# A change to a kernel

A Trainium2 kernel in Tile for eight cores. Each change is traced through the code before it is run; then its result is given, and at the end why.

## The inputs

From the reference program:

~~~python
D_MODEL = 1024
BATCH = 1
SEQ = 256
DEPTH = 2
GLA_HEADS = 4
GLA_KEY = D_MODEL // 2
GLA_VAL = D_MODEL
GLA_DK = GLA_KEY // GLA_HEADS
GLA_DV = GLA_VAL // GLA_HEADS
GLA_GATE_RANK = 16
GLA_TAU = 16.0
GLA_CHUNK = 64
GLA_SPLITS = (GLA_KEY, GLA_KEY, GLA_VAL, GLA_VAL, GLA_GATE_RANK)
GLA_COLS = 2 * GLA_KEY + 2 * GLA_VAL + GLA_GATE_RANK
RWKV_DIM = D_MODEL // 2
RWKV_HEAD = 64
RWKV_HEADS = RWKV_DIM // RWKV_HEAD
RWKV_DECAY_RANK = 64
RWKV_A_RANK = 64
RWKV_G_RANK = 128
RWKV_SPLITS = (RWKV_DIM, RWKV_DECAY_RANK, RWKV_DIM, RWKV_DIM, RWKV_A_RANK, RWKV_G_RANK)
RWKV_COLS = 3 * RWKV_DIM + RWKV_DECAY_RANK + RWKV_A_RANK + RWKV_G_RANK
RWKV_LN_EPS = 64e-5
N_IN = GLA_COLS + RWKV_COLS + 2 * D_MODEL
FFN_DIM = ((8 * D_MODEL // 3 + 255) // 256) * 256
N_EXPERTS = 8
MOE_TOP_K = 2
MOE_FFN = 7 * D_MODEL // 2
N_DENSE = (DEPTH + 1) // 2
N_MOE = DEPTH // 2
NORM_EPS = 1e-6
kernel_name = 'hybrid_gla_rwkv7_moe_adaln'
~~~

The reference program's inputs, by name, type and shape, before any split over the cores:

~~~text
x: bfloat16 [1, 256, 1024]
c: bfloat16 [1, 1024]
w_ada: bfloat16 [2, 1024, 6144]
b_ada: bfloat16 [2, 6144]
ln1_g: bfloat16 [2, 1024]
ln2_g: bfloat16 [2, 1024]
w_in: bfloat16 [2, 1024, 6928]
gla_alpha_up: bfloat16 [2, 16, 512]
gla_alpha_b: bfloat16 [2, 512]
gla_norm_g: bfloat16 [2, 1024]
gla_w_o: bfloat16 [2, 1024, 1024]
rwkv_mu: bfloat16 [2, 1792]
rwkv_w0: bfloat16 [2, 512]
rwkv_w2: bfloat16 [2, 64, 512]
rwkv_a0: bfloat16 [2, 512]
rwkv_a2: bfloat16 [2, 64, 512]
rwkv_g2: bfloat16 [2, 128, 512]
rwkv_k_k: bfloat16 [2, 512]
rwkv_k_a: bfloat16 [2, 512]
rwkv_r_k: bfloat16 [2, 8, 64]
rwkv_lnx_g: bfloat16 [2, 512]
rwkv_lnx_b: bfloat16 [2, 512]
rwkv_w_o: bfloat16 [2, 512, 1024]
w_out: bfloat16 [2, 1024, 1024]
ffn_w1: bfloat16 [1, 1024, 2816]
ffn_w3: bfloat16 [1, 1024, 2816]
ffn_w2: bfloat16 [1, 2816, 1024]
moe_router: bfloat16 [1, 1024, 8]
moe_w1: bfloat16 [1, 8, 1024, 3584]
moe_w3: bfloat16 [1, 8, 1024, 3584]
moe_w2: bfloat16 [1, 8, 3584, 1024]
lnf_g: bfloat16 [1024]
~~~

## The kernel

This version passes the check below. Parts that the changes do not touch are left out, as marked.

~~~python
import math
from concourse import mybir, bass
from concourse.masks import make_identity
from concourse.kernels.custom_comms import mesh
A = mybir.AluOpType
F = mybir.ActivationFunctionType
BF = mybir.dt.bfloat16
F32 = mybir.dt.float32
HF = mybir.dt.float16
X = mybir.AxisListType.X
# ... lines 11 to 17 stand in the diff
    for n in ("ln1_g", "ln2_g", "gla_norm_g", "rwkv_w0", "rwkv_a0", "rwkv_k_k", "rwkv_k_a", "rwkv_lnx_g", "rwkv_lnx_b"):
        s[n] = (None, ALL)
    for n in ("rwkv_w2", "rwkv_a2", "rwkv_g2", "gla_w_o", "rwkv_w_o", "w_out", "ffn_w1", "ffn_w3", "ffn_w2"):
        s[n] = (None, None, ALL)
    s["x"] = (None, None, ALL)
# ... lines 23 to 30 left out
def kernel(tc, ins, outs):
    nc = tc.nc
    V, S, P, D, Q = nc.vector, nc.scalar, nc.gpsimd, nc.sync, nc.tensor
# ... lines 34 to 38 left out
    cst = tc.sbuf_pool(name="cst", bufs=1)
    wts = tc.sbuf_pool(name="wts", bufs=1)
    act = tc.sbuf_pool(name="act", bufs=1)
    psp = tc.psum_pool(name="psp", bufs=1)
    with cst as cst, wts as wts, act as act, psp as psp:
        cnt = [0]
# ... lines 45 to 51 stand in the diff
        def at(shape, dt, name, bufs=1, cls=CLS):
            n = math.prod(shape[1:]) * (4 if dt == F32 else 2)
            cnt[0] += 1
            for lim, tag, b in cls:
                if n <= lim:
                    return (act if cls is CLS else mix[0]).tile(shape, dt, name=f"{name}_{cnt[0]}", tag=tag, bufs=b)
# ... lines 58 to 61 left out
        with tc.manual_schedule(engines={mybir.EngineType.Activation, mybir.EngineType.PE, mybir.EngineType.Pool}):
            ident = cst.tile([128, 128], BF, name="ident")
            make_identity(nc, ident[:])
# ... lines 65 to 69 left out
            V.tensor_copy(identf[:], ident[:])
            ones_b = cst.tile([128, 128], BF, name="ones_b")
            V.memset(ones_b[:], 1.0)
            zb = cst.tile([128, 128], BF, name="zb")
            V.memset(zb[:], 0.0)
# ... lines 75 to 79 left out
            V.tensor_tensor(out=cen[:], in0=ident[:64, :64], in1=c64[:], op=A.subtract)
# ... lines 81 to 85 left out
            eps6 = cst.tile([128, 1], F32, name="eps6")
            eps5 = cst.tile([128, 1], F32, name="eps5")
            epsl = cst.tile([128, 1], F32, name="epsl")
            iota = cst.tile([128, 256], F32, name="iota")
# ... lines 90 to 96 left out
            V.memset(eps6[:], 1e-6)
            V.memset(eps5[:], 1e-5)
            V.memset(epsl[:], 64e-5 / 4096.0)
            def late_consts():
                for m, op, cm, st in ((mstr, A.is_gt, -1, 1), (minc, A.is_ge, -1, 1), (mlow, A.is_gt, 1, -1)):
                    P.memset(m[:], 1.0)
                    P.affine_select(out=m[:], in_=m[:], pattern=[[0, 2], [st, 128]], compare_op=op, fill=0.0, base=0, channel_multiplier=cm)
# ... lines 104 to 108 left out
                P.iota(iota[:], [[1, 256]], base=0, channel_multiplier=0, allow_small_or_imprecise_dtypes=True)
# ... lines 110 to 115 left out
            def after(x, y, sync=True):
                c = mybir.DependencyClass.Sync if sync else mybir.DependencyClass.NoSync
                tc.add_manual_dep(x.ins, y.ins.name, mybir.DependencyInfo(c, mybir.DependencyReason.DATA), reason="order")
# ... lines 119 to 125 left out
            def vload(g, name, src, n, w=128, c0=0, new=True, eng=None):
# ... lines 127 to 130 left out
                (eng or P).dma_start(out=vrs[g][r:r + n, c0:c0 + w], in_=src)
            def bada(g, l, q, eng):
                vload(g, f"bada{l}", ins["b_ada"][l].rearrange("(s c) -> s c", s=6)[:, bass.ds(q * 128, 128)], 6, eng=eng)
            S.preload_act_table_set("exp_and_others")
# ... lines 135 to 140 left out
            for nm, parts in MU:
                c0 = 0
                for i, (o, dyn, w) in enumerate(parts):
                    sl = bass.ds(ppid * 64 + o, w) if dyn else slice(o, o + w)
                    vload(1, "mu" + nm, ins["rwkv_mu"][:, sl], 2, w, c0, i == 0)
                    c0 += w
            for nm in ("k_k", "w0", "a0"):
                vload(1, nm, ins["rwkv_" + nm][:, :], 2, 64)
            def late_q():
                def add(name, src, w):
# ... lines 151 to 153 left out
                    queue.append(lambda: (vrs[3][r:r + 2, 0:w], src))
                for nm in ("k_a", "lnx_g", "lnx_b"):
                    add(nm, ins["rwkv_" + nm][:, :], 64)
# ... lines 157 to 162 left out
            rtb = cst.tile([128, 8], BF, name="rtb")
            queue = []
            issued = []
            def pump(n, gate=None, depth=4):
                for _ in range(min(n, len(queue))):
                    dst, src = queue.pop(0)()
                    i = D.dma_start(out=dst, in_=src)
                    if issued:
                        after(i, issued[-1], False)
                    if gate is not None:
                        after(i, gate)
                        gate = None
                    if len(issued) >= depth and dst.free_size() > 128:
                        after(i, issued[-depth])
                    issued.append(i)
            wada = [None, None]
            ada_r = {}
            def ada_q(ss):
                def mk(s_):
                    def f():
                        if wada[0] is None:
                            wada[0] = wts.tile([128, 8, 2, 128], BF, name="wada0", tag="moe", bufs=NM)
# ... lines 185 to 187 left out
            def ada_block_q(l, i, base, n):
                def mk(h):
                    def f():
                        if (l, i) not in ada_r:
                            ada_r[l, i] = wts.tile([128, 8, 128 * n], BF, name=f"wadr{l}{i}", tag="moe", bufs=NM)
# ... lines 193 to 195 left out
            def small_q():
                queue.append(lambda: (vrs[2][0:6, :], ins["b_ada"][1].rearrange("(s c) -> s c", s=6)[:, bass.ds(spid * 128, 128)]))
                queue.append(lambda: (vrs[2][6:7, :], ins["lnf_g"][:].unsqueeze(0)))
                queue.append(lambda: (rtb[:], ins["moe_router"][0]))
            win = [None, None]
            WCOL = {"k": (64, 3088 + 576, 64, 64), "r": (0, 3088, 64, 64), "wd": (192, 3088 + 512, 0, 64), "v": (128, 3088 + 1088, 64, 64),
                    "ad": (384, 3088 + 1600, 0, 64), "gd": (256, 3088 + 1664, 0, 128), "pa": (448, 3072, 0, 16),
                    "q": (512, 0, -128, 128), "kg": (640, 512, -128, 128), "vg": (768, 1024, 128, 128), "pg": (896, 2048, 128, 128),
                    "ga": (1024, 4880, 128, 128), "gb": (1152, 5904, 128, 128)}
            WA = ("k", "r", "wd", "v", "ad", "pa", "gd")
            WB = ("ga", "gb", "pg", "vg", "kg", "q")
            def win_q(l, names):
                def mk(nm, h):
                    def f():
                        if win[l] is None:
                            win[l] = wts.tile([128, 8, 1280], BF, name=f"win{l}", tag="win")
                        d0, s0, mul, w = WCOL[nm]
# ... lines 213 to 216 left out
                for nm in names:
                    queue.extend([mk(nm, 0), mk(nm, 1)] if l == 1 and WCOL[nm][3] == 128 else [mk(nm, None)])
            lw = [{}, {}]
            LW = {"w2": ([64, 64], lambda l: ins["rwkv_w2"][l]), "a2": ([64, 64], lambda l: ins["rwkv_a2"][l]),
                  "g2": ([128, 64], lambda l: ins["rwkv_g2"][l]), "aup": ([16, 128], lambda l: ins["gla_alpha_up"][l]),
                  "wo": ([128, 8, 128], lambda l: ins["gla_w_o"][l].rearrange("(p k) c -> p k c", k=8)),
                  "rwo": ([128, 4, 128], lambda l: ins["rwkv_w_o"][l].rearrange("(p k) c -> p k c", k=4)),
                  "wout": ([128, 8, 128], lambda l: ins["w_out"][l].rearrange("(p k) c -> p k c", k=8))}
            def lw_q(l, names):
# ... lines 226 to 232 stand in the diff
            MT = [(0, 128), (128, 128), (256, 96)]
            fw = {}
            def ffn_q():
                def one(nm):
                    def f(h):
                        def g():
                            if nm not in fw:
                                fw[nm] = wts.tile([128, 8, 352], BF, name="f" + nm, tag="moe", bufs=NM)
                            return fw[nm][:, 4 * h:4 * h + 4, :], ins["ffn_" + nm][0].rearrange("(k p) c -> p k c", p=128)[:, 4 * h:4 * h + 4, :]
                        return g
                    return [f(0), f(1)]
                def two(j, m0, M):
                    def f():
                        if "w2" not in fw:
                            fw["w2"] = wts.tile([128, 3, 8, 128], BF, name="fw2", tag="moe", bufs=NM)
# ... lines 248 to 251 left out
            mox, nmox = [None], [0]
            MSUB = 4
            def moe_src(n, fc, i):
                k0, kn = i * 8 // MSUB, 8 // MSUB
                if n == "w2":
                    src = ins["moe_w2"][0, 0][fc * 512:(fc + 1) * 512, :].rearrange("(f p) c -> p f c", p=128)
                    return slice(k0 // 2, (k0 + kn) // 2), src[:, k0 // 2:(k0 + kn) // 2, :]
                return slice(k0, k0 + kn), ins["moe_" + n][0, 0].rearrange("(k p) c -> p k c", p=128)[:, k0:k0 + kn, fc * 512:(fc + 1) * 512]
# ... lines 260 to 267 stand in the diff
                    def f():
                        if (n, fc) not in mw:
                            if fc == 2 and n != "w1":
                                t = wts.tile([128, 2, 8, 512], BF, name="mwin", tag="win")
                                mw["w3", fc], mw["w2", fc] = t[:, 0, :, :], t[:, 1, :, :].rearrange("p k c -> p (k c)").rearrange("p (f c) -> p f c", f=4)
                            else:
                                mw[n, fc] = moe_tile(n, fc)[:]
                        sl, src = moe_src(n, fc, i)
                        return mw[n, fc][:, sl, :], src
                    return f
                for n in ("w1", "w3", "w2"):
                    queue.extend(mk(n, i) for i in range(MSUB))
# ... lines 280 to 284 left out
            FREE = len(queue)
# ... lines 286 to 288 left out
            lw_q(0, ("wo", "rwo", "wout"))
# ... lines 290 to 296 left out
            N1 = len(queue) - FREE - N0 - N0W
            ada_block_q(1, 1, 384, 3)
            win_q(1, WB)
            N2 = len(queue) - FREE - N0 - N0W - N1
            lw_q(1, ("wo", "rwo", "wout"))
            N4 = 3 + 2 * MSUB
            N3 = 7 * MSUB
            for fc in range(7):
                moe_q(fc)
            pump(FREE)
            tabs = {}
            def columns(g):
                n = nrow[g]
                pv = ps()
                Q.matmul(pv[:, 0:n], lhsT=vrs[g][:n, :], rhs=ident[:n, :n], start=True, stop=True)
# ... lines 312 to 326 left out
            for t in range(2):
                Q.matmul(pxt[:, t * 128:(t + 1) * 128], lhsT=xtok[:, t, :], rhs=ident[:], start=True, stop=True)
# ... lines 329 to 333 left out
            S.activation(out=cth[:], in_=tabs[0]["vec"][:, 0:8], func=F.Tanh, scale=0.5)
            cact = cst.tile([128, 8], HF, name="cact")
            V.scalar_tensor_tensor(out=cact[:], in0=cth[:], scalar=1.0, in1=tabs[0]["hlf"][:, 0:8], op0=A.add, op1=A.mult)
            mod = cst.tile([128, 2, 6], F32, name="mod")
            def adaln_first():
                for s_ in (1, 0):
# ... lines 340 to 342 left out
                    V.tensor_scalar(out=mod[:, 0, s_:s_ + 1], in0=pm[:, 0:1], scalar1=vc("bada0", s_), scalar2=None, op0=A.add)
            def adaln_rest(l):
# ... lines 345 to 353 left out
                allgather(moA[:], mo[:], "R p f -> S p R f")
                g, r = row[f"bada{l}"]
                mv = moA[:].rearrange("p r s -> p (r s)").rearrange("p (s b) -> p s b", b=8)[:, :, bass.ds(vpid, 1)].rearrange("p s o -> p (s o)")
                V.tensor_tensor(out=mod[:, l, s0:6], in0=mv, in1=tabs[g]["vec"][:, r + s0:r + 6], op=A.add)
            gp = cst.tile([128, 4], F32, name="gp")
            gh = cst.tile([128, 4], F32, name="gh")
            def gains(l, i):
                s_, nm = ((1, "ln1"), (4, "ln2"))[i]
                V.scalar_tensor_tensor(out=gp[:, 2 * l + i:2 * l + i + 1], in0=mod[:, l, s_:s_ + 1], scalar=1.0, in1=vc(nm, l), op0=A.add, op1=A.mult)
            def gate_half(l):
                V.tensor_scalar(out=gh[:, 2 * l:2 * l + 1], in0=mod[:, l, 2:3], scalar1=0.5, scalar2=None, op0=A.mult)
            LN_SET, EXP_SET = "natural_log_exp_and_others", "exp_and_others"
            def allgather(dst, src, pat, sizes=None, stream=None):
                mesh.tile_mesh_allgather_device(tc, dst, src, pat, sizes, replica_groups=G8, stream=stream)
            NW = 19
            def rstd(xT, nm, nw=NW):
                sq = at([128, 256], BF, "sq", 2)
                S.activation(out=sq[:], in_=xT[:], func=F.Square)
                S.preload_act_table_set(LN_SET)
                p1 = ps()
                Q.matmul(p1[0:1, 0:256], lhsT=ones_b[:, 0:1], rhs=sq[:], start=True, stop=True)
# ... lines 375 to 377 left out
                allgather(ss8[:], ss[:], "R p f -> S (R p) f")
                warm(6)
                p2 = ps()
                Q.matmul(p2[:, 0:256], lhsT=k8[:], rhs=ss8[:], start=True, stop=True)
                warm(nw)
                lg = at([128, 256], F32, "lnms", 2)
                S.activation(out=lg[:], in_=p2[:, 0:256], func=F.Ln, bias=eps6[:, 0:1])
                rs = at([128, 256], F32, "rs", 2)
                S.activation(out=rs[:], in_=lg[:], func=F.Exp, scale=-0.5)
# ... lines 387 to 390 left out
            def normed(l, which, nw=NW):
                i = 2 * l + which
                rs = rstd(xT_cur[0], f"{l}{which}", nw)
                xg = at([128, 256], F32, "xg", 2)
                P.tensor_scalar(out=xg[:], in0=xT_cur[0][:], scalar1=gp[:, i:i + 1], scalar2=None, op0=A.mult)
                xs = at([128, 256], F32, "xs", 2)
                V.tensor_tensor(out=xs[:], in0=xg[:], in1=rs[:], op=A.mult)
                hm = at([128, 256], HF, "hm", 2)
                sh = mod[:, l, 3 * which:3 * which + 1]
                V.tensor_scalar(out=hm[:], in0=xs[:], scalar1=sh, scalar2=None, op0=A.add)
                return xs, hm, sh
            xT_cur = [xT]
            wz = cst.tile([128, 256], BF, name="wz")
            V.memset(wz[:], 0.0)
            def warm(n):
                p = ps()
                for _ in range(n):
                    Q.matmul(p[:, 0:256], lhsT=ident[:], rhs=wz[:], start=True, stop=True)
            ts = lambda j: slice(j * 128, (j + 1) * 128)
            def halves(t):
                return t.rearrange("p (j t) -> p j t", j=2)
            def chunks(t):
                return t.rearrange("p (c t) -> p c t", t=64)
            def mixer(l):
                w, d = win[l], lw[l]
                _, hm, _ = normed(l, 0)
                h = hT[0]
                allgather(h[:, :, H0:H0 + 256], hm[:], "R p f -> S p R f")
                S.preload_act_table_set(EXP_SET)
# ... lines 420 to 432 left out
                def shift_tmp(p, nm, M):
                    t = mt([128, 256], F32, "shtmp")
                    S.activation(out=t[:M], in_=p[:M, 1:257], func=F.Identity, scale=vc("mu" + nm, l, M, "omv"))
                    return t
                def shifted(o, p, t, nm, a, b):
                    V.scalar_tensor_tensor(out=o, in0=p[a:b, 0:256], scalar=vc("mu" + nm, l, b, "vec", a), in1=t[a:b, :], op0=A.mult, op1=A.add)
                p_rk, first = proj(0, 128)
                pump(N0 if l == 0 else N3, first)
# ... lines 441 to 446 left out
                S.activation(out=sqk[:], in_=kT[:], func=F.Square, scale=vc("k_k", l, 64))
# ... lines 448 to 455 left out
                if l == 0:
                    columns(3)
                    for i in range(2):
                        V.tensor_scalar(out=rkb[i][:], in0=ones_b[:64, :64], scalar1=vc("r_k", i, 64), scalar2=None, op0=A.mult)
                p_ad, _ = proj(384, 80)
                t3 = shift_tmp(p_ad, "ad", 64)
                p_gab = ps("pg")
                gproj(p_gab, 0, 1024)
                warm(3)
                pss = ps()
                for j in range(2):
                    Q.matmul(pss[:, j:j + 1], lhsT=sqk[:, ts(j)], rhs=ones_b[:64, 0:1], start=True, stop=True)
# ... lines 468 to 475 left out
                S.activation(out=thw[:], in_=pz[:64, 0:256], func=F.Tanh, scale=0.5, bias=vc("w0", l, 64, "hlf"))
# ... lines 477 to 486 left out
                S.activation(out=tha[:], in_=pza[:64, 0:256], func=F.Tanh, scale=0.5, bias=vc("a0", l, 64, "hlf"))
                pab = gt([16, 256], HF, "pab")
                S.activation(out=pab[:], in_=p_ad[64:80, 1:257], func=F.Copy)
# ... lines 490 to 492 left out
                S.activation(out=Lam, in_=chunks(cl[:]), func=F.Exp, scale=-KAP)
                iLam = mt([64, 256], F32, "iLam")
                S.activation(out=iLam[:], in_=cl[:], func=F.Exp, scale=KAP)
                V.tensor_tensor(out=dgi[:], in0=identf[:].unsqueeze(1).to_broadcast([128, 2, 128]),
                                in1=inv[:].unsqueeze(2).to_broadcast([128, 2, 128]), op=A.mult)
# ... lines 498 to 521 left out
                pz2 = ps("pg")
                Q.matmul(pz2[:, 0:256], lhsT=d["aup"][:], rhs=pab[:], start=True, stop=True)
                azb = gt([128, 256], F32, "azb")
                S.activation(out=azb[:], in_=pz2[:, 0:256], func=F.Abs, bias=vc("alb", l))
                p_g = ps("pg")
# ... lines 527 to 533 left out
                V.tensor_tensor(out=Y[:], in0=halves(pA[:, 0:256]), in1=mstr[:], op=A.mult)
# ... lines 535 to 559 left out
                def g1():
                    V.scalar_tensor_tensor(out=sil[:], in0=thp[:], scalar=1.0, in1=p_g[:, 0:256], op0=A.add, op1=A.mult)
                    lz = gt([128, 256], F32, "lz")
                    S.activation(out=lz[:], in_=ez[:], func=F.Ln, bias=1.0)
# ... lines 564 to 568 left out
                def g2():
                    eb = gt([128, 256], F32, "eb")
                    S.activation(out=eb[:], in_=G["bc"][:], func=F.Exp, scale=1.0 / 16.0)
                    ieb = gt([128, 256], F32, "ieb")
                    S.activation(out=ieb[:], in_=G["bc"][:], func=F.Exp, scale=-1.0 / 16.0)
# ... lines 574 to 576 left out
                    ebl = chunks(eb[:])[:, :, 63:64].to_broadcast([128, 4, 64])
# ... lines 578 to 581 left out
                def g3():
                    pat = ps("pg")
# ... lines 584 to 586 left out
                    V.tensor_tensor(out=att[:], in0=halves(pat[:, 0:256]), in1=minc[:], op=A.mult)
                    pvk = ps("pg")
                    for j in range(2):
                        Q.matmul(pvk[:, ts(j)], lhsT=vgT[:, ts(j)], rhs=ident[:], start=True, stop=True)
                    for j in range(2):
                        Q.matmul(pvk[:, 256 + j * 128:384 + j * 128], lhsT=G["kd"][:, ts(j)], rhs=ident[:], start=True, stop=True)
                    vk = gt([128, 4, 128], HF, "vk")
                    S.activation(out=vk[:].rearrange("p a t -> p (a t)"), in_=pvk[:], func=F.Copy)
                    G.update(att=att, vk=vk)
                def g4(n):
                    vk = G["vk"]
                    if n == 0:
                        G["pkv"] = [ps("pg"), ps("pg")]
# ... lines 600 to 610 left out
                    S.activation(out=gb[:], in_=gn[:], func=F.Copy)
                    G[n + 1] = gb
                def g5():
                    sqo = gt([128, 256], BF, "sqo")
                    pO = ps("pg")
# ... lines 616 to 622 left out
                def g5b():
                    pO, sqo = G["pO"], G["sqo"]
                    S.activation(out=sqo[:], in_=pO[:, 0:256], func=F.Square)
                    po1 = ps("pg")
                    Q.matmul(po1[0:1, 0:256], lhsT=ones_b[:, 0:1], rhs=sqo[:], start=True, stop=True)
# ... lines 628 to 630 left out
                    allgather(sso8[:], sso[:], "R p f -> S (R p) f")
# ... lines 632 to 634 left out
                def g6():
                    warm(12)
                    po2 = ps("pg")
                    Q.matmul(po2[:, 0:256], lhsT=sel8[:], rhs=G["sso8"][:], start=True, stop=True)
                    lno = gt([128, 256], F32, "lno")
                    S.activation(out=lno[:], in_=po2[:, 0:256], func=F.Ln, bias=eps5[:, 0:1])
                    rso = gt([128, 256], F32, "rso")
                    S.activation(out=rso[:], in_=lno[:], func=F.Exp, scale=-0.5)
# ... lines 643 to 645 left out
                    allgather(uaA[:], ua[:], "R (q k) t -> S (R q) k t", {"q": 16})
                    G["uaA"] = uaA
                LamL = Lam[:, :, 63:64].to_broadcast([64, 4, 64])
# ... lines 649 to 652 left out
                E = {}
                def e1():
# ... lines 655 to 657 left out
                    S.activation(out=E["gT"][:], in_=pg_[:64, 0:256], func=F.Copy)
                    pbk = ps()
                    for j in range(2):
                        Q.matmul(pbk[:, j * 128:j * 128 + 64], lhsT=bbar[:, ts(j)], rhs=ident[:64, :64], start=True, stop=True)
                        Q.matmul(pbk[:, j * 128 + 64:j * 128 + 128], lhsT=kbar[:, ts(j)], rhs=ident[:64, :64], start=True, stop=True)
                    BK = mt([128, 2, 2, 64], HF, "BK")
                    S.activation(out=BK[:].rearrange("p j a t -> p (j a t)"), in_=pbk[:, 0:256], func=F.Copy)
                    E["BK"] = BK
                def e2():
# ... lines 667 to 671 left out
                    V.tensor_tensor(out=E["RbT"][:], in0=halves(pA2[:, 0:256]), in1=minc[:], op=A.mult)
                    E["RkT"] = mt([128, 2, 128], HF, "RkT")
                    V.tensor_tensor(out=E["RkT"][:], in0=halves(pA2[:, 256:512]), in1=minc[:], op=A.mult)
# ... lines 675 to 681 left out
                def e0():
                    V.tensor_tensor(out=AkT[:], in0=halves(pK[:, 0:256]), in1=mstr[:], op=A.mult)
                    pR = ps()
                    for j in range(2):
                        Q.matmul(pR[:, j * 128:j * 128 + 64], lhsT=AR[:, j, 0, :], rhs=ident[:64, :64], start=True, stop=True)
                        Q.matmul(pR[:, j * 128 + 64:j * 128 + 128], lhsT=AkT[:, j, :], rhs=Vc[:, j, :], start=True, stop=True)
                    R = mt([128, 256], HF, "R")
                    S.activation(out=R[:], in_=pR[:, 0:256], func=F.Copy)
                    E["R"] = R
                def e6():
                    S.activation(out=thg[:], in_=gdT[:], func=F.Tanh, scale=0.5)
                    S.activation(out=thp[:], in_=p_g[:, 0:256], func=F.Tanh, scale=0.5)
                    S.preload_act_table_set(LN_SET)
                    P.tensor_scalar(out=sg[:], in0=thg[:], scalar1=0.5, scalar2=0.5, op0=A.mult, op1=A.add)
                def e7():
                    S.activation(out=vgT[:], in_=p_g[:, 256:512], func=F.Copy)
                    if l == 0:
                        pump(N0W)
# ... lines 700 to 705 left out
                def square(i):
# ... lines 707 to 714 left out
                    S.activation(out=Yn[:].rearrange("p j t -> p (j t)"), in_=pq[:, 256:512], func=F.Copy)
# ... lines 716 to 719 left out
                def apply(i):
                    pr_ = ps()
                    for j in range(2):
                        Q.matmul(pr_[:, ts(j)], lhsT=YX[i][0][:, j, :], rhs=E["R"][:, ts(j)], start=True, stop=True)
                    Rn = mt([128, 256], HF, "R")
                    V.tensor_tensor(out=Rn[:], in0=pr_[:, 0:256], in1=E["R"][:], op=A.add)
                    E["R"] = Rn
                square(0)
                warm(2)
                p_kq = G["p_kq"] = ps("pg")
# ... lines 730 to 735 left out
                warm(3)
# ... lines 737 to 742 left out
                warm(3)
# ... lines 744 to 747 left out
                warm(3)
# ... lines 749 to 753 left out
                warm(3)
# ... lines 755 to 760 left out
                warm(3)
                g3()
                apply(5)
                R = E["R"]
                Rv = R[:].rearrange("p (j a t) -> p j a t", j=2, a=2)
# ... lines 766 to 780 left out
                S.activation(out=Sb[1][:], in_=pH[0][:64, 0:64], func=F.Copy)
                Gm = mt([64, 2, 64], HF, "Gm")
                Hs = mt([64, 2, 64], F32, "Hs")
                for n in (1, 2):
# ... lines 785 to 787 left out
                    S.activation(out=Hs[:, n - 1, :], in_=pH[n % 2][:64, o:o + 64], func=F.Copy)
# ... lines 789 to 792 left out
                V.tensor_tensor(out=Qm[:], in0=halves(pQ[:64, 0:256]), in1=AR[:, :, 1, :], op=A.add)
# ... lines 794 to 809 left out
                S.activation(out=sqy[:], in_=pY[:64, 0:256], func=F.Square)
# ... lines 811 to 813 left out
                S.activation(out=lnv[:], in_=pvr[:64, 0:256], func=F.Ln, bias=epsl[:64, 0:1])
                rsd = mt([64, 256], F32, "rsd")
                S.activation(out=rsd[:], in_=lnv[:], func=F.Exp, scale=-0.5)
                y1 = mt([64, 256], F32, "y1")
                V.scalar_tensor_tensor(out=y1[:], in0=pY[:64, 0:256], scalar=vc("lnx_g", l, 64), in1=rsd[:], op0=A.mult, op1=A.mult)
                y2 = mt([64, 256], F32, "y2")
                V.tensor_tensor(out=y2[:], in0=y1[:], in1=E["bl"][:], op=A.add)
                ub = mt([64, 256], HF, "ub")
                V.tensor_tensor(out=ub[:], in0=y2[:], in1=E["gT"][:], op=A.mult)
                ubA = at([128, 4, 256], HF, "ubA")
# ... lines 824 to 830 stand in the diff
                mb = mt([128, 256], F32, "mb")
                V.scalar_tensor_tensor(out=mb[:], in0=tgb[:], scalar=1.0, in1=pyb[:, 0:256], op0=A.add, op1=A.mult)
                warm(13)
                pya = ps()
                for k in range(8):
                    Q.matmul(pya[:, 0:256], lhsT=d["wo"][:, k, :], rhs=uaA[:, k, :], start=k == 0, stop=k == 7)
# ... lines 837 to 841 left out
                allgather(mgA[:], mg[:], "R (q k) t -> S (R q) k t", {"q": 16})
                warm(24)
                pxo = ps()
                for k in range(8):
                    Q.matmul(pxo[:, 0:256], lhsT=d["wout"][:, k, :], rhs=mgA[:, k, :], start=k == 0, stop=k == 7)
# ... lines 847 to 852 stand in the diff
                allgather(h[:, :, H0:H0 + 256], hm[:], "R p f -> S p R f")
                S.preload_act_table_set(EXP_SET)
                acs = []
                first = None
                for j, (m0, M) in enumerate(MT):
                    p1, p3 = ps(), ps()
                    for pp, nm in ((p1, "w1"), (p3, "w3")):
                        for k in range(8):
                            i = Q.matmul(pp[:M, 0:256], lhsT=fw[nm][:, k, m0:m0 + M], rhs=h[:, k, H0:H0 + 256], start=k == 0, stop=k == 7)
                            first = first or i
                    if j == 0:
                        pump(N2, None, 2)
                    th = at([128, 256], F32, "fth", 2)
                    S.activation(out=th[:M], in_=p1[:M, 0:256], func=F.Tanh, scale=0.5)
                    u = at([128, 256], F32, "fu", 2)
                    V.scalar_tensor_tensor(out=u[:M], in0=th[:M], scalar=1.0, in1=p1[:M, 0:256], op0=A.add, op1=A.mult)
                    a = at([128, 256], HF, "fa", 3)
                    V.scalar_tensor_tensor(out=a[:M], in0=p3[:M, 0:256], scalar=0.5, in1=u[:M], op0=A.mult, op1=A.mult)
                    aA = at([128, 8, 256], HF, f"faA{j}")
                    allgather(aA[:M], a[:M], "R p f -> S p R f", None, "b" if j == 1 else None)
# ... lines 873 to 881 stand in the diff
                for j, (m0, M) in enumerate(MT):
                    for k in range(8):
                        Q.matmul(p[:, 0:256], lhsT=fw["w2"][:M, j, k, :], rhs=acs[j][:M, k, :], start=j == 0 and k == 0, stop=j == 2 and k == 7)
                xn = at([128, 256], F32, "xT", 2)
                V.scalar_tensor_tensor(out=xn[:], in0=p[:, 0:256], scalar=mod[:, l, 5:6], in1=xT_cur[0][:], op0=A.mult, op1=A.add)
# ... lines 887 to 921 stand in the diff
                m1 = mx[:, :, 0:1].rearrange("p t o -> p (t o)")
                m2 = mx[:, :, 1:2].rearrange("p t o -> p (t o)")
                dd = at([128, 2, 2], F32, "dd")
                V.tensor_tensor(out=dd[:, 0, :], in0=m2, in1=m1, op=A.subtract)
                V.tensor_tensor(out=dd[:, 1, :], in0=le[:], in1=m1, op=A.subtract)
                sel = at([128, 2], F32, "sel")
                V.tensor_tensor(out=sel[:], in0=le[:], in1=m2, op=A.is_ge)
                selb = at([128, 2], BF, "selb")
                V.tensor_copy(selb[:], sel[:])
                pp0, pp1 = ps("pg"), ps("pg")
                Q.matmul(pp0[:, 0:1], lhsT=ustr[:], rhs=selb[:, 0:1], start=True, stop=True)
                Q.matmul(pp1[:, 0:1], lhsT=ones_b[:], rhs=selb[:, 0:1], start=True, stop=False)
                Q.matmul(pp1[:, 0:1], lhsT=ustr[:], rhs=selb[:, 1:2], start=False, stop=True)
                pos = at([128, 2], F32, "pos")
                V.tensor_copy(pos[:, 0:1], pp0[:, 0:1])
                V.tensor_copy(pos[:, 1:2], pp1[:, 0:1])
                pc = ps("pg")
                for t in range(2):
                    Q.matmul(pc[0:1, 0:1], lhsT=selb[:, t:t + 1], rhs=ones_b[:, 0:1], start=t == 0, stop=t == 1)
                cn = at([1, 1], mybir.dt.int32, "cn")
                V.tensor_scalar(out=cn[:], in0=pc[0:1, 0:1], scalar1=1.0, scalar2=float(W), op0=A.max, op1=A.min)
# ... lines 943 to 953 stand in the diff
                V.tensor_scalar(out=den[:], in0=ee[:, 0, :], scalar1=1.0, scalar2=None, op0=A.add)
                V.reciprocal(out=den[:], in_=den[:])
                cmb = at([128, 2], F32, "cmb")
                V.tensor_tensor(out=cmb[:], in0=ee[:, 1, :], in1=den[:], op=A.mult)
                V.tensor_tensor(out=cmb[:], in0=cmb[:], in1=sel[:], op=A.mult)
# ... lines 959 to 965 stand in the diff
                    for kk in range(2):
# ... lines 967 to 977 stand in the diff
                    for t in range(2):
                        Q.matmul(ppt[:, st * 256 + t * 128:st * 256 + (t + 1) * 128], lhsT=PW[:, t, st * 128:(st + 1) * 128], rhs=ident[:], start=True, stop=True)
                PT = at([128, 2, 256], BF, "PT")
# ... lines 981 to 994 stand in the diff
                    for hh in range(2):
                        p1, p3 = pb[2 * hh], pb[2 * hh + 1]
                        for pp, wt in ((p1, wt1), (p3, wt3)):
                            for f2 in range(2):
                                ft = 2 * hh + f2
                                for k in range(8):
                                    Q.matmul(pp[:, f2 * W:(f2 + 1) * W].shape_from_register(sreg), lhsT=wt[:, k, ft * 128:(ft + 1) * 128],
                                             rhs=heT[:, k, :].shape_from_register(sreg), start=k == 0, stop=k == 7)
                        th = at([128, 512], F32, "mth")
                        S.activation(out=th[:], in_=p1[:], func=F.Tanh, scale=0.5)
                        u = at([128, 512], F32, "mu_")
                        V.scalar_tensor_tensor(out=u[:], in0=th[:], scalar=1.0, in1=p1[:], op0=A.add, op1=A.mult)
                        ac = at([128, 2, W], BF, "mac")
                        V.scalar_tensor_tensor(out=ac[:].rearrange("p f s -> p (f s)"), in0=p3[:], scalar=0.5, in1=u[:], op0=A.mult, op1=A.mult)
                        acs.append(ac)
                    if prev is not None:
                        down(prev)
# ... lines 1012 to 1040 stand in the diff
                    else:
                        S.activation(out=dst, in_=po[:], func=F.Copy)
                got = at([128, 8, 256], HF, "got")
                mesh.tile_mesh_alltoall_device(tc, got[:], part[:], replica_groups=G8)
                px = ps()
                for r in range(8):
                    Q.matmul(px[:, 0:256], lhsT=ident[:], rhs=got[:, r, :], start=r == 0, stop=r == 7)
                xn = at([128, 256], F32, "xT", 2)
                V.scalar_tensor_tensor(out=xn[:], in0=px[:, 0:256], scalar=mod[:, l, 5:6], in1=xT_cur[0][:], op0=A.mult, op1=A.add)
                xT_cur[0] = xn
            mixpool = tc.sbuf_pool(name="mix", bufs=1)
# ... lines 1052 to 1058 left out
            moxpool = tc.sbuf_pool(name="mox", bufs=1)
            mox[0] = moxpool.__enter__()
            pump(10, None, 2)
            moe(1)
            moxpool.__exit__(None, None, None)
            xf = xT_cur[0]
            yf = at([128, 256], HF, "yf")
            V.tensor_scalar(out=yf[:], in0=xf[:], scalar1=vc("lnf", 0), scalar2=None, op0=A.mult)
# ... lines 1067 to 1097 stand in the diff
~~~

## The check

Each version is built for the chip and then run in the instruction-level simulator with its race detector on. The run must end, and the outputs must be finite and agree with the reference within bounds. A version can fail by a data race, a semaphore race, a deadlock, NaN or inf, wrong values, a read of memory that it has not written, or a refusal by the build. The simulator fills memory that was never written with NaN and refuses most reads of bytes that still belong to an earlier tile. Tile gives a tile its slot at its first write; tiles of one tag take their slots in the order in which the code first writes them, while other ready work may be reordered; a deadlock over slots is found when the kernel is built.

## Change 1, to the kernel above

~~~diff
--- before.py
+++ after.py
@@ -11,7 +11,7 @@
 G8 = [list(range(8))]
 ALL = ("core_a", "core_b", "hbm")
 KAP = 0.5 * math.exp(-0.5)
-NM = 8
+NM = 9
 H0 = 16
 def input_shard_spec():
     s = {}
@@ -45,7 +45,7 @@
         def ps(tag="ps"):
             cnt[0] += 1
             return psp.tile([128, 512], F32, name=f"ps{cnt[0]}", tag=tag, bufs=5 if tag == "ps" else 3)
-        CLS = ((64, "s64", 14), (256, "s256", 2), (512, "s512", 8), (1024, "s1k", 10), (2048, "s2k", 5), (4096, "s4k", 5))
+        CLS = ((64, "s64", 14), (256, "s256", 2), (512, "s512", 8), (1024, "s1k", 10), (2048, "s2k", 5), (4160, "s4k", 4))
         MCLS = ((64, "m64", 4), (256, "m256", 8), (512, "m512", 18), (1024, "m1k", 15), (1040, "mlam", 2))
         GCLS = ((256, "g256", 4), (512, "g512", 12), (1024, "g1k", 14))
         mix = [None]
@@ -226,7 +226,7 @@
                 def mk(nm):
                     def f():
                         shp, src = LW[nm]
-                        lw[l][nm] = wts.tile(shp, BF, name=f"{nm}{l}", tag=nm, bufs=2)
+                        lw[l][nm] = wts.tile(shp, BF, name=f"{nm}{l}", tag=nm, bufs=1 if nm in ("wo", "rwo", "wout") else 2)
                         return lw[l][nm][:], src(l)
                     return f
                 queue.extend(mk(nm) for nm in names)
@@ -260,8 +260,8 @@
             def moe_tile(n, fc):
                 shp = [128, 4, 1024] if n == "w2" else [128, 8, 512]
                 nmox[0] += 1
-                if NM < nmox[0] <= NM + 6:
-                    return mox[0].tile(shp, BF, name=f"m{n}{fc}", tag="mox", bufs=6)
+                if NM < nmox[0] <= NM + 5:
+                    return mox[0].tile(shp, BF, name=f"m{n}{fc}", tag="mox", bufs=5)
                 return wts.tile(shp, BF, name=f"m{n}{fc}", tag="moe", bufs=NM)
             def moe_q(fc):
                 def mk(n, i):
@@ -824,7 +824,7 @@
                 allgather(ubA[:], ub[:], "R (q k) t -> S (R q) k t", {"q": 16}, "b")
                 g6()
                 uaA = G["uaA"]
-                pump(N1 if l == 0 else MSUB, None, 2)
+                pump(N1 if l == 0 else 2 * MSUB, None, 2)
                 pyb = ps()
                 for k in range(4):
                     Q.matmul(pyb[:, 0:256], lhsT=d["rwo"][:, k, :], rhs=ubA[:, k, :], start=k == 0, stop=k == 3)
@@ -847,6 +847,10 @@
                 xn = at([128, 256], F32, "xT", 2)
                 V.scalar_tensor_tensor(out=xn[:], in0=pxo[:, 0:256], scalar=gh[:, 2 * l:2 * l + 1], in1=xT_cur[0][:], op0=A.mult, op1=A.add)
                 xT_cur[0] = xn
+            rtf = cst.tile([128, 8], F32, name="rtf")
+            shb = cst.tile([128, 128], F32, name="shb")
+            shA = cst.tile([128, 8], F32, name="shA")
+            shr = cst.tile([128, 8], F32, name="shr")
             def ffn(l):
                 _, hm, _ = normed(l, 1)
                 h = hT[1]
@@ -873,9 +877,15 @@
                     acs.append(aA)
                 columns(2)
                 adaln_rest(1)
+                V.tensor_copy(rtf[:], rtb[:])
+                V.tensor_scalar(out=shb[:], in0=mod[:, 1, 3:4].to_broadcast([128, 128]), scalar1=1.0, scalar2=None, op0=A.mult)
+                allgather(shA[:].unsqueeze(2), shb[:, 0:1], "R p f -> S p R f", None, "b")
                 gains(1, 0)
                 gains(1, 1)
                 gate_half(1)
+                psr = ps()
+                Q.matmul(psr[:, 0:8], lhsT=shb[:], rhs=rtf[:], start=True, stop=True)
+                V.tensor_copy(shr[:], psr[:, 0:8])
                 pump(N4, None, 2)
                 warm(8)
                 p = ps()
@@ -887,35 +897,47 @@
                 xT_cur[0] = xn
             W = 256
             def moe(l):
-                xs, hm, sh = normed(l, 1, 6)
-                S.preload_act_table_set(EXP_SET)
-                hf = at([128, 256], F32, "hf")
-                V.tensor_scalar(out=hf[:], in0=xs[:], scalar1=sh, scalar2=None, op0=A.add)
-                rtf = cst.tile([128, 8], F32, name="rtf")
-                V.tensor_copy(rtf[:], rtb[:])
+                i3 = 2 * l + 1
+                sq = at([128, 256], BF, "sq", 2)
+                S.activation(out=sq[:], in_=xT_cur[0][:], func=F.Square)
+                S.preload_act_table_set(LN_SET)
+                xg = at([128, 256], F32, "xg", 2)
+                V.tensor_scalar(out=xg[:], in0=xT_cur[0][:], scalar1=gp[:, i3:i3 + 1], scalar2=None, op0=A.mult)
+                hm = at([128, 256], HF, "hm", 2)
+                V.tensor_copy(hm[:], xg[:])
                 pl = ps()
                 for t in range(2):
-                    Q.matmul(pl[:, t * 8:(t + 1) * 8], lhsT=hf[:, t * 128:(t + 1) * 128], rhs=rtf[:], start=True, stop=True)
+                    Q.matmul(pl[:, 16 + t:17 + t], lhsT=sq[:, t * 128:(t + 1) * 128], rhs=ones_b[:, 0:1], start=True, stop=True)
+                for t in range(2):
+                    Q.matmul(pl[:, t * 8:(t + 1) * 8], lhsT=xg[:, t * 128:(t + 1) * 128], rhs=rtf[:], start=True, stop=True)
+                lgp = at([128, 26], F32, "lgp")
+                V.tensor_copy(lgp[:, 18:26], shr[:])
+                V.tensor_copy(lgp[:, 0:18], pl[:, 0:18])
+                lgA = at([128, 8, 26], F32, "lgA")
+                allgather(lgA[:], lgp[:], "R p f -> S p R f")
+                pt = ps()
+                for t in range(2):
+                    Q.matmul(pt[:, t * 128:(t + 1) * 128], lhsT=hm[:, t * 128:(t + 1) * 128], rhs=ident[:], start=True, stop=True)
+                hk = at([128, 2, 128], HF, "hk")
+                V.tensor_copy(hk[:].rearrange("p t d -> p (t d)"), pt[:, 0:256])
+                hkA = at([128, 8, 256], HF, "hkA")
+                allgather(hkA[:], hk[:].rearrange("p t d -> p (t d)"), "R p f -> S p R f", None, "b")
                 pb = [ps() for _ in range(4)]
                 def clear(b_):
                     S.activation(out=halves(b_[:]), in_=wz[:].unsqueeze(1).to_broadcast([128, 2, 256]), func=F.Copy)
                 clear(pb[0])
                 clear(pb[1])
-                lgp = at([128, 16], F32, "lgp")
-                V.tensor_copy(lgp[:], pl[:, 0:16])
-                lgA = at([128, 8, 16], F32, "lgA")
-                allgather(lgA[:], lgp[:], "R p f -> S p R f")
-                pt = ps()
-                for t in range(2):
-                    Q.matmul(pt[:, t * 128:(t + 1) * 128], lhsT=hm[:, t * 128:(t + 1) * 128], rhs=ident[:], start=True, stop=True)
-                hk = at([128, 2, 128], HF, "hk")
-                S.activation(out=hk[:].rearrange("p t d -> p (t d)"), in_=pt[:, 0:256], func=F.Copy)
-                hkA = at([128, 8, 256], HF, "hkA")
-                allgather(hkA[:], hk[:].rearrange("p t d -> p (t d)"), "R p f -> S p R f", None, "b")
+                warm(8)
+                lgr = at([128, 26], F32, "lgr")
+                V.tensor_reduce(out=lgr[:], in_=lgA[:].rearrange("p r e -> p e r"), axis=X, op=A.add)
+                lnm = at([128, 2], F32, "lnm")
+                S.activation(out=lnm[:], in_=lgr[:, 16:18], func=F.Ln, scale=1.0 / 1024.0, bias=eps6[:, 0:1])
+                rst = at([128, 2], F32, "rst")
+                S.activation(out=rst[:], in_=lnm[:], func=F.Exp, scale=-0.5)
                 lg = at([128, 16], F32, "lg")
-                V.tensor_reduce(out=lg[:], in_=lgA[:].rearrange("p r e -> p e r"), axis=X, op=A.add)
                 mx = at([128, 2, 8], F32, "mx")
                 for t in range(2):
+                    V.scalar_tensor_tensor(out=lg[:, t * 8:(t + 1) * 8], in0=lgr[:, t * 8:(t + 1) * 8], scalar=rst[:, t:t + 1], in1=lgr[:, 18:26], op0=A.mult, op1=A.add)
                     V.max(out=mx[:, t, :], in_=lg[:, t * 8:(t + 1) * 8])
                 le = at([128, 2], F32, "le")
                 V.tensor_copy(le[:], lg[:].rearrange("p (t e) -> p t e", t=2)[:, :, bass.ds(vpid, 1)].rearrange("p t o -> p (t o)"))
@@ -943,11 +965,14 @@
                 nreg = nc.values_load(cn[0:1, 0:1], engines=[mybir.EngineType.PE], min_val=1, max_val=W)
                 sreg = Q.shape_register(0)
                 Q.move_shape([sreg], [[(1, nreg)]])
-                Pm = at([128, 2, 256], BF, "Pm")
+                selr = at([128, 2], F32, "selr")
+                V.tensor_tensor(out=selr[:], in0=sel[:], in1=rst[:], op=A.mult)
+                Pm = at([128, 2, 256], HF, "Pm")
                 for t in range(2):
-                    V.tensor_scalar(out=Pm[:, t, :], in0=iota[:], scalar1=pos[:, t:t + 1], scalar2=sel[:, t:t + 1], op0=A.is_equal, op1=A.mult)
+                    V.tensor_scalar(out=Pm[:, t, :], in0=iota[:], scalar1=pos[:, t:t + 1], scalar2=selr[:, t:t + 1], op0=A.is_equal, op1=A.mult)
                 ee = at([128, 2, 2], F32, "ee")
                 S.activation(out=ee[:], in_=dd[:], func=F.Exp)
+                S.preload_act_table_set(EXP_SET)
                 clear(pb[2])
                 clear(pb[3])
                 den = at([128, 2], F32, "den")
@@ -959,7 +984,6 @@
                 PW = at([128, 2, 256], BF, "PW")
                 for t in range(2):
                     V.tensor_scalar(out=PW[:, t, :], in0=iota[:], scalar1=pos[:, t:t + 1], scalar2=cmb[:, t:t + 1], op0=A.is_equal, op1=A.mult)
-                part = at([128, 8, 256], HF, "part")
                 heT = at([128, 8, W], BF, "heT")
                 for q4 in range(4):
                     pg = ps("pg")
@@ -967,11 +991,12 @@
                         k = q4 * 2 + kk
                         for t in range(2):
                             i = Q.matmul(pg[:, kk * W:(kk + 1) * W], lhsT=hkA[:, k, t * 128:(t + 1) * 128], rhs=Pm[:, t, :], start=t == 0, stop=t == 1)
-                    dst = heT[:, q4 * 2:q4 * 2 + 2, :].rearrange("p k s -> p (k s)")
-                    if q4 % 2 == 0:
-                        S.activation(out=dst, in_=pg[:], func=F.Copy)
-                    else:
-                        V.tensor_copy(dst, pg[:])
+                    for kk in range(2):
+                        k = q4 * 2 + kk
+                        if kk == 0:
+                            S.activation(out=heT[:, k, :], in_=pg[:, kk * W:(kk + 1) * W], func=F.Identity, bias=shA[:, k:k + 1])
+                        else:
+                            V.tensor_scalar(out=heT[:, k, :], in0=pg[:, kk * W:(kk + 1) * W], scalar1=shA[:, k:k + 1], scalar2=None, op0=A.add)
                 pump(len(queue), i)
                 ppt = ps("pg")
                 for st in range(2):
@@ -981,14 +1006,14 @@
                 V.tensor_copy(PT[:], halves(ppt[:]))
                 py = [ps("pg"), ps("pg"), ps("pg"), ps()]
                 for b_ in py:
-                    Q.matmul(b_[:], lhsT=zb[:], rhs=zb[:, 0:1].to_broadcast([128, 512]), start=True, stop=False)
+                    clear(b_)
                 prev = None
                 def down(prev):
                     fc, acs, wt2 = prev
-                    for ft in range(4):
-                        for m in range(8):
-                            Q.matmul(py[m // 2][:, (m % 2) * W:(m % 2) * W + W].shape_from_register(sreg), lhsT=wt2[:, ft, m * 128:(m + 1) * 128],
-                                     rhs=acs[ft // 2][:, ft % 2, :].shape_from_register(sreg), start=False, stop=fc == 6 and ft == 3 and m % 2 == 1)
+                    order = [(ft, m) for ft in range(4) for m in range(8)] if fc < 6 else [(ft, m) for m in range(8) for ft in range(4)]
+                    for ft, m in order:
+                        Q.matmul(py[m // 2][:, (m % 2) * W:(m % 2) * W + W].shape_from_register(sreg), lhsT=wt2[:, ft, m * 128:(m + 1) * 128],
+                                 rhs=acs[ft // 2][:, ft % 2, :].shape_from_register(sreg), start=fc == 0 and ft == 0 and m % 2 == 0, stop=fc == 6 and ft == 3 and m % 2 == 1)
                 for fc in range(7):
                     wt1, wt3, wt2 = mw["w1", fc], mw["w3", fc], mw["w2", fc]
                     acs = []
@@ -1012,29 +1037,30 @@
                     prev = (fc, acs, wt2)
                 down(prev)
                 yT = at([128, 8, W], HF, "yT")
+                ysb = at([128, 2, 1024], HF, "ysb")
+                part = at([128, 8, 256], HF, "part")
                 for q4 in range(4):
                     dst = yT[:, 2 * q4:2 * q4 + 2, :].rearrange("p m s -> p (m s)")
                     if q4 % 2 == 0:
                         S.activation(out=dst, in_=py[q4][:], func=F.Copy)
                     else:
                         V.tensor_copy(dst, py[q4][:])
-                ysb = [at([128, 1024], HF, f"ysb{st}") for st in range(2)]
-                for hh in range(2):
+                for q4 in range(4):
+                    ptr = ps()
                     for st in range(2):
-                        ptr = ps()
-                        for m4 in range(4):
-                            Q.matmul(ptr[:, m4 * 128:(m4 + 1) * 128], lhsT=yT[:, 4 * hh + m4, st * 128:(st + 1) * 128], rhs=ident[:], start=True, stop=True)
-                        dst = ysb[st][:, hh * 512:(hh + 1) * 512]
-                        if st == 0:
-                            S.activation(out=dst, in_=ptr[:], func=F.Copy)
-                        else:
-                            V.tensor_copy(dst, ptr[:])
+                        for mm in range(2):
+                            Q.matmul(ptr[:, st * 256 + mm * 128:st * 256 + (mm + 1) * 128], lhsT=yT[:, 2 * q4 + mm, st * 128:(st + 1) * 128], rhs=ident[:], start=True, stop=True)
+                    dst, src = ysb[:, :, q4 * 256:(q4 + 1) * 256], halves(ptr[:])
+                    if q4 % 2 == 0:
+                        S.activation(out=dst, in_=src, func=F.Copy)
+                    else:
+                        V.tensor_copy(dst, src)
                 for q2 in range(4):
                     po = ps("pg")
                     for mm in range(2):
                         m = 2 * q2 + mm
                         for st in range(2):
-                            Q.matmul(po[:, mm * 256:(mm + 1) * 256], lhsT=ysb[st][:, m * 128:(m + 1) * 128], rhs=PT[:, st, :], start=st == 0, stop=st == 1)
+                            Q.matmul(po[:, mm * 256:(mm + 1) * 256], lhsT=ysb[:, st, m * 128:(m + 1) * 128], rhs=PT[:, st, :], start=st == 0, stop=st == 1)
                     dst = part[:, 2 * q2:2 * q2 + 2, :].rearrange("p m s -> p (m s)")
                     if q2 % 2 == 0:
                         V.tensor_copy(dst, po[:])
@@ -1067,31 +1093,29 @@
             sqf = at([128, 256], BF, "sqf")
             S.activation(out=sqf[:], in_=xf[:], func=F.Square)
             S.preload_act_table_set(LN_SET)
-            pf = ps()
+            pf, psf = ps(), ps()
             for t in range(2):
                 Q.matmul(pf[:, t * 128:(t + 1) * 128], lhsT=yf[:, t * 128:(t + 1) * 128], rhs=ident[:], start=True, stop=True)
-            yk = at([128, 256], HF, "yk")
-            V.tensor_copy(yk[:], pf[:, 0:256])
-            ykA = at([128, 2, 8, 128], HF, "ykA")
-            allgather(ykA[:], halves(yk[:]), "R p t d -> S p t R d")
-            psf = ps()
             for t in range(2):
                 Q.matmul(psf[:, t:t + 1], lhsT=sqf[:, t * 128:(t + 1) * 128], rhs=ones_b[:, 0:1], start=True, stop=True)
-            sf = at([128, 2], F32, "sf")
-            V.tensor_copy(sf[:], psf[:, 0:2])
-            sfA = at([128, 8, 2], F32, "sfA")
-            allgather(sfA[:], sf[:], "R p f -> S p R f", None, "b")
+            yk = at([128, 260], HF, "yk")
+            V.tensor_copy(yk[:, 0:256], pf[:, 0:256])
+            V.tensor_copy(yk[:, 256:260].bitcast(F32), psf[:, 0:2])
+            ykA = at([128, 8, 260], HF, "ykA")
+            allgather(ykA[:], yk[:], "R p f -> S p R f")
             sfs = at([128, 2], F32, "sfs")
-            V.tensor_reduce(out=sfs[:], in_=sfA[:].rearrange("p r t -> p t r"), axis=X, op=A.add)
+            V.tensor_reduce(out=sfs[:], in_=ykA[:, :, 256:260].bitcast(F32).rearrange("p r t -> p t r"), axis=X, op=A.add)
             lnf_ = at([128, 2], F32, "lnf")
             S.activation(out=lnf_[:], in_=sfs[:], func=F.Ln, scale=1.0 / 1024.0, bias=eps6[:, 0:1])
             rf = at([128, 2], F32, "rf")
             S.activation(out=rf[:], in_=lnf_[:], func=F.Exp, scale=-0.5)
             for t in range(2):
                 ob = at([128, 1024], BF, "ob")
-                src = ykA[:, t, :, :].rearrange("p r d -> p (r d)")
+                src = ykA[:, :, t * 128:(t + 1) * 128]
+                dst = ob[:].rearrange("p (r d) -> p r d", r=8)
                 if t == 0:
-                    V.tensor_scalar(out=ob[:], in0=src, scalar1=rf[:, t:t + 1], scalar2=None, op0=A.mult)
+                    V.tensor_scalar(out=dst, in0=src, scalar1=rf[:, t:t + 1], scalar2=None, op0=A.mult)
                 else:
-                    S.activation(out=ob[:], in_=src, func=F.Copy, scale=rf[:, t:t + 1])
+                    S.activation(out=dst[:, 0:4, :], in_=src[:, 0:4, :], func=F.Copy, scale=rf[:, t:t + 1])
+                    V.tensor_scalar(out=dst[:, 4:8, :], in0=src[:, 4:8, :], scalar1=rf[:, t:t + 1], scalar2=None, op0=A.mult)
                 (D if t == 0 else S).dma_start(out=out[0, t * 128:(t + 1) * 128, :], in_=ob[:])
~~~

### Trace

1. The hunks in order.
 - `NM` goes 8 to 9 (tag `moe`, 8 KiB slots).
 - `s4k` becomes limit 4160 with 4 slots.
 - `wo`, `rwo`, `wout` get one slot.
 - `mox` drops to 5 slots.
 - The mixer's layer 1 pump goes 4 to 8.
 - Four `cst` tiles appear: `rtf`, `shb`, `shA`, `shr`.
 - `ffn` adds a gather of the shift and the matmul `psr`.
 - `moe` drops `normed`, gathers raw logits, squares and shift in one `lgp` of 26 columns, and moves `clear`.
 - `Pm` becomes HF and carries `rst`; `heT` gets `shA` as bias.
 - `py` is zeroed by `clear`, with a real `start`; `down` has a new order at fc 6.
 - `ysb` is one tile.
 - The tail packs `psf` into `yk` by bitcast.

2. Tiles of expert weights. `MSUB` is 4, so each fc queues 12 pieces. `N4 = 3 + 2 * MSUB` takes three `lw` loads and pieces 0-7. `N3` takes 28, giving 8-35. The mixer now takes 8, giving 36-43. Can a piece reach `mox[0]` before that pool opens? Calls to `moe_tile` run fc0: 1-3, fc1: 4-6, fc2: 7 only (w3 and w2 go to `mwin`), fc3: 8, 9, 10. Tile 9 is fc3 w3, pieces 40-43; tile 10 begins at piece 44. `NM < nmox[0] <= NM + 5` sends 10-14 to `mox`, and piece 44 is first touched by `pump(10, None, 2)`, after `moxpool.__enter__()`. The boundary is exact. Tiles 15-19 return to `moe`. Tile 15 is fc5 w3 and needs a slot that the tiles of fc0 give back, which PE reaches without needing tile 15.

3. One slot for `wo`, `rwo`, `wout`. The layer 1 loads are the three entries in front of the moe pieces, pumped by `pump(N4, None, 2)` in `ffn`. By then mixer 0 has written its reads in `pyb`, `pya`, `pxo`. The load waits on matmuls that come earlier in PE order, so no cycle forms.

4. Space while the mix pool is open. Added: 8192 for the ninth `moe` slot. Removed: `wo` 2048, `rwo` 1024, `wout` 2048, and 20480 - 16640 = 3840 from `s4k`. That is -768. New in `cst`: `shb` 512, `shA` 32, `shr` 32; `rtf` was already there. Net -192. One class may grow: `lgp` and `lgr` are 104 bytes and fall in `s256`; whether that tag already held a larger tile lies in omitted lines. At worst 2 x 128 = 256 bytes would make the net +64. The total cannot be formed. With `mox` one slot smaller, the moe phase is lower still.

5. Slots in `s4k`. `ykA` is 8 x 260 x 2 = 4160 bytes, just inside the limit. In moe the first writes are `hkA`, `heT`, `yT`, `ysb`, `part`, `got`. `part` is fifth and needs `hkA`, whose last read is the `heT` matmul; `got` needs `heT`, dead after fc 6. In `ffn` three `faA` tiles follow `mgA`. Four slots hold. In `s64`, from `lnm` to `cmb`, there are 14 tiles for 14 slots.

6. PSUM tags. In `ps`, first writes are `pl`, `pt`, `pb[0]`, `pb[1]`, the warm tile: five. `pb[2]` and `pb[3]` take slots whose readers, the copies to `lgp` and `hk`, do not depend on later ACT work. `py[3]` takes the fifth slot after the warm tile. In `pg`, four gather tiles and `ppt` precede `py[0..2]`; ACT's `clear` waits for the copies out of those tiles, which do not wait on that clear. The `ptr` tiles need `pb` released, which the reads of fc 6 do before `yT` is made.

7. Accumulation in `py`. Does a `start` on one half destroy the other? At fc 0, ft 0, m 0 the start clears the written bits of the whole bank, data untouched, and overwrites `sreg` columns. m 1 has no start, finds its bits clear and overwrites. From ft 1 on, both halves add. The PSUM page of the Trainium skill states exactly this: a first matmul clears bits over the bank, not data, and ScalarE writes leave bits alone. Columns past `sreg` keep ScalarE's zeros, so `py[q4][:]` reads written values. At fc 6 the order is m then ft, with no start; the sums are unchanged, and the stop falls on odd m at ft 3, the last matmul in each bank.

8. The router arithmetic. `lgr[:, 0:16]` is the sum over cores of xg·W, `16:18` the sum of squares, `18:26` the shift times W. `lnm` takes Ln of sum/1024 + eps, `rst` is its inverse root, and `lg = lgr * rst + shift`. That equals the old normed product, since `rst` is per token and tokens are on partitions. `shr` comes from `shb`, 128 equal columns of the shift, so each token row is alike.

9. Who writes what first? `shb` reads `mod[:, 1, 3:4]` after `adaln_rest(1)`. `rtf` reads `rtb`, which `small_q` queues straight behind the `vrs[2]` rows that `columns(2)` uses just above. Where `small_q` is called is left out; its three entries are contiguous. `gp` column 3 is filled by `gains(1, 1)`.

10. `heT`. `Pm` carries `sel * rst`, so the gather gives x·g·rs of the selected token, and `shA[:, k:k+1]` adds core k's shift on matching partitions. Empty slots now hold the shift, but the expert matmuls cut columns by `sreg`. HF holds unnormalised `xg` unless the residual is enormous. The Identity bias is a [128,1] operand, legal on ScalarE. Ln and Exp share `LN_SET`, as the ScalarE page says; the Tanh comes after `preload_act_table_set(EXP_SET)`.

11. Return path. `ptr` column st*256 + mm*128 holds slot block st, feature block 2*q4 + mm; `halves(ptr[:])` matches `ysb[:, :, q4*256:...]`, read back at `ysb[:, st, m*128:...]`. Consistent.

12. The tail. `yk[:, 256:260].bitcast(F32)` starts at byte 512, a multiple of 4. In `ykA` the row is 520 bytes, 130 words, so the F32 view is offset 128, step 130, count 2. Every byte of `yk` is written before the gather. Can the halves, seen as HF, look like NaN? Some low halves could, but the gather copies same dtype to same dtype and the F32 view alone is computed on; the bodies of `mesh` are not printed. `dst[:, 0:4, :]` and `dst[:, 4:8, :]` cover `ob` between them.

13. Weighing. No printed line yields a fault. The riskiest new access is the F32 view inside the HF gather, closed by the aligned offset and step of step 12. What remains open is a few bytes of `s256` and how strict the simulator is on half-words in transit. The forecast is a pass.

Verdict before the run: it passes the check (chance of passing: 77 in 100).

### Result

The version produced NaN or inf.

~~~text
concourse.bass_interp.WorkerFailure: Worker process crashed during simulation: 1 (exit code 1), 2 (exit code 1), 3 (exit code 1), 4 (exit code 1), 6 (exit code 1), 7 (exit code 1), 8 (exit code 1)
Worker 1 raised bass_rust.NonfiniteError: yk_510_3043 has 8 nan elements, 0.02403846153846154%
(The other workers' errors are in this exception's `raised`, and on stderr.)
~~~

## Trying a fix

The message printed for worker 1 counts 8 NaN elements in `yk_510_3043`: 8 of the 128 * 260 = 33280 elements of `yk` are 0.024038 %, so the whole tile was judged as HF. `yk[:, 256:260].bitcast(F32)` holds two F32 square sums per partition, 256 in all. The low 16 bits of each are plain mantissa; seen as HF, about one in 32 has all five exponent bits set, which predicts 8. Step 12 asked about this and wrongly dismissed it. The line that sets it off is `allgather(ykA[:], yk[:], ...)` over the packed HF tile. A repair can keep one gather but type it so that every element is finite. Both tiles become F32, with HF views for the token values. No other printed line bitcasts.

~~~diff
--- before.py
+++ after.py
@@ -1099,11 +1099,11 @@
             for t in range(2):
                 Q.matmul(psf[:, t:t + 1], lhsT=sqf[:, t * 128:(t + 1) * 128], rhs=ones_b[:, 0:1], start=True, stop=True)
-            yk = at([128, 260], HF, "yk")
-            V.tensor_copy(yk[:, 0:256], pf[:, 0:256])
-            V.tensor_copy(yk[:, 256:260].bitcast(F32), psf[:, 0:2])
-            ykA = at([128, 8, 260], HF, "ykA")
+            yk = at([128, 130], F32, "yk")
+            V.tensor_copy(yk[:].bitcast(HF)[:, 0:256], pf[:, 0:256])
+            V.tensor_copy(yk[:, 128:130], psf[:, 0:2])
+            ykA = at([128, 8, 130], F32, "ykA")
             allgather(ykA[:], yk[:], "R p f -> S p R f")
             sfs = at([128, 2], F32, "sfs")
-            V.tensor_reduce(out=sfs[:], in_=ykA[:, :, 256:260].bitcast(F32).rearrange("p r t -> p t r"), axis=X, op=A.add)
+            V.tensor_reduce(out=sfs[:], in_=ykA[:, :, 128:130].rearrange("p r t -> p t r"), axis=X, op=A.add)
             lnf_ = at([128, 2], F32, "lnf")
             S.activation(out=lnf_[:], in_=sfs[:], func=F.Ln, scale=1.0 / 1024.0, bias=eps6[:, 0:1])
@@ -1112,5 +1112,5 @@
             for t in range(2):
                 ob = at([128, 1024], BF, "ob")
-                src = ykA[:, :, t * 128:(t + 1) * 128]
+                src = ykA[:].bitcast(HF)[:, :, t * 128:(t + 1) * 128]
                 dst = ob[:].rearrange("p (r d) -> p r d", r=8)
                 if t == 0:
~~~

A finite HF value in the upper half of a word never has its five exponent bits all set, so the F32 exponent cannot be all ones: every packed word is finite, and the sums are ordinary F32. Sizes stay 520 and 4160 bytes, in the same tags. New is the bitcast from F32 down to HF, on a whole tile and then sliced. The remaining risk is that view, or wrong values which the stop at `yk` hid. Neither weighs much. Chance of passing: 86 in 100.

The patched version passed the check.

The run confirms that with `yk` and `ykA` typed `F32` the check passes; the patched version was not run on a chip. The patch only quiets the check: the same bytes travel in the same single gather, and nothing of the change is given up. "No other printed line bitcasts" is false: the `tensor_reduce` into `sfs` did too, and the patch mends it. That the gather's read raised the error is a reading of the message, which names only the tile.

## Why change 1 failed

The rule: the check judges the bytes that an instruction or a DMA reads in the dtype of the view through which it reads them. The gather reads `yk[:]` with no bitcast, so as fp16, whatever type the sums are later read as. Before the change the sums stood in tiles of their own, `sf` and `sfA`, both `F32`, and crossed in a gather of their own, so no half of a float32 was ever taken for an fp16 value.

On a chip only the checker objects: source and destination share one dtype, and the sums are read only as float32 (not run).

The trace in hindsight. Step 12 reached the place and closed it wrongly. It asked "Can the halves, seen as HF, look like NaN?", answered "Some low halves could", then closed because "the F32 view alone is computed on". That assumed the check looks only at values used in arithmetic. The check as described fails a version for NaN or inf and does not limit that to values used in arithmetic.

No count was made; with it, "some could" would have read as nearly certain on each core. Step 13 then named this access as the riskiest and called it closed by alignment and step, which concern where the bytes lie, not their value as fp16. It did leave open "how strict the simulator is on half-words in transit", which was the deciding question, yet it still forecast a pass.

The recounted numbers elsewhere hold: the tile boundary at piece 44, the -768 bytes, the 4160 bytes per partition of `ykA` and the 130-word step. The patched version keeps those last two.

To carry over. When float32 values are packed through a bitcast into a 16-bit float tile that is then moved or read in that dtype, count how many halves will read as NaN or inf in the dtype of the view that reads them. Packing fp16 pairs into a float32 tile does not have this risk while the fp16 values are finite.
